# A change to a kernel

A Trainium2 kernel in raw Bass. Each change is traced through the code before it is run; then its result is given, and at the end why.

## The inputs

From the reference program:

~~~python
D_MODEL = 2048
BATCH = 1
SEQ = 256
DEPTH = 1
MEM_LEN = 256
MIX_W = D_MODEL
LRU_W = MIX_W // 4
LRU_BLOCKS = 4
LRU_CONV = 4
LRU_C = 8.0
ML_W = 3 * MIX_W // 8
ML_HEADS = 4
ML_DH = ML_W // ML_HEADS
ML_QKV_BLOCK = 4
ML_CONV = 4
ML_CHUNK = 128
MO_W = MIX_W - LRU_W - ML_W
MO_HEADS = 6
MO_DH = MO_W // MO_HEADS
MOBA_BLOCK = 256
MOBA_TOPK = 3
MOBA_Q_CHUNK = 16
XA_HEADS = 4
XA_DH = 128
XA_W = XA_HEADS * XA_DH
RMS_EPS = 1e-6
LN_EPS = 1e-5
NEG_INF = -1e30
SPLIT_SIZES = (LRU_W, LRU_W, ML_W, ML_W, ML_W, ML_HEADS, ML_HEADS, MO_W, MO_W, MO_W, MO_W)
IN_COLS = sum(SPLIT_SIZES)
SPLIT_POINTS = tuple(int(v) for v in np.cumsum(SPLIT_SIZES)[:-1])
DEPTH_2 = 2
GRID_W = 64
CTX_LEN = 256
N_MIXERS = 2
N_POOL_LAYERS = (DEPTH_2 + N_MIXERS - 1) // N_MIXERS
N_MLA_LAYERS = DEPTH_2 // N_MIXERS
POOL_WIDTH = D_MODEL
POOL_GROUPS = 4
POOL_GROUP_DIM = POOL_WIDTH // POOL_GROUPS
POOL_WINDOWS = (2, 4, 8, 16)
MLA_HEADS = 16
Q_LORA_RANK = 512
KV_LORA_RANK = 512
Q_BLOCK = 128
def setup_inputs(seed=0):
    out = dict(first_inputs(seed))
    for name, value in second_inputs(seed + 1).items():
        if name != "x":
            out[name + "_2"] = value
    return out
def setup_inputs(seed=0):
    import zlib
    import numpy as np
    out = dict(_drawn_inputs(seed))
    spreads = {}
    factors = {'mix_norm_g': 2.87,
     'lru_ba': 8.0,
     'lru_bx': 8.0,
     'ml_conv_b': 5.031,
     'ml_bi': 64.0,
     'ml_norm_g': 7.864,
     'xa_norm_g': 8.0,
     'mem_norm_g': 8.0,
     'ada_b_2': 3.274,
     'pool_b_grp_2': 8.0,
     'mla_q_norm_2': 3.429}
    for name, (base, spread) in spreads.items():
        noise = np.random.default_rng([zlib.crc32(name.encode()), seed]).standard_normal(out[name].shape)
        drawn = base * np.exp(spread * noise) if base else spread * noise
        out[name] = jnp.asarray(drawn.astype(out[name].dtype))
    for name, factor in factors.items():
        out[name] = (out[name] * factor).astype(out[name].dtype)
    return out
~~~

## The kernel

This version passes the check below. Parts that the changes do not touch are left out, as marked.

~~~python
from contextlib import ExitStack
import numpy as np
import concourse.bass as bass
from concourse import mybir
F32 = mybir.dt.float32
F32R = mybir.dt.float32r
ACT = mybir.ActivationFunctionType
ALU = mybir.AluOpType
AX = mybir.AxisListType
P = 128
T = 256
D = 2048
KD = D // P
GW = 512
KC = 4
# ... lines 16 to 18 left out
class Product:
    def __init__(self, name, w, chunks, groups, tiles, seqs, kind, k_groups=1, stride=GW, width=None, pack=None,
                 half=0, src="xs", dest=None, col0=0, korder=None, banks=8):
        self.name, self.w = name, w
        self.chunks = chunks
        self.groups = groups
        self.tiles = tiles
        self.seqs = seqs
        self.kind = kind
        self.stride = stride
        self.width = width or tiles * P
        self.pack = pack
        self.half = half
        self.src = src
        self.dest = dest
        self.col0 = col0
        self.korder = korder or list(range(chunks))
        self.banks = banks
        self.primed = 0
RINGS = {8: [0, 1, 2, 3, 5, 6, 7], 5: [0, 1, 2, 3, 7], 6: [0, 1, 2, 3, 6, 7], 4: [0, 1, 2, 3]}
def plan(steps):
    chunk = tile = turn = 0
    banks = 8
    count = {"dve": 0, "act": 0}
    last = {}
    for p in steps:
# ... lines 45 to 49 left out
        p.bank, p.bank_wait = {}, {}
        if p.banks != banks:
            turn, banks = 0, p.banks
        for i in range(p.groups):
            for n in range(p.tiles):
                if p.banks == 2:
                    bank = 2 * (i % 2) + n // 2
                    count[p.freed] += 1
                    p.bank[i, n], p.bank_wait[i, n] = bank, None if n % 2 else last.get(bank)
# ... lines 59 to 64 left out
                p.bank[i, n], p.bank_wait[i, n] = bank, last.get(bank)
# ... lines 66 to 86 left out
XAK, XAV = 32, 36
CT0 = 16
# ... lines 89 to 94 left out
class Steps:
    def __init__(self, sem, order):
        self.sem, self.order, self.done = sem, {key: n + 1 for n, key in enumerate(order)}, 0
        self.chain = None
    def inc(self, ins, *key):
        self.done += 1
        assert self.order[key] == self.done, (key, self.order[key], self.done)
        ins.then_inc(self.sem, 1)
        if self.chain:
            self.chain.wait_ge(self.sem, self.done)
    def wait(self, eng, *key):
        eng.wait_ge(self.sem, self.order[key])
def build(nc, a, out):
    w_in, w_out = a["w_in"][0], a["w_out"][0]
# ... lines 109 to 115 stand in the diff
    mixa = Product("mixa", w_out, 2, 4, 4, 1, "add1", half=1, dest=0, korder=[0, 1], banks=2)
    mixo = Product("mixo", w_out, 2, 4, 4, 1, "add1", half=1, dest=0, korder=[2, 3], banks=2)
    xq = Product("xq", wq, 4, 1, 4, 1, "root1", dest=40, banks=5)
    xo = Product("xo", wo, 1, 4, 4, 1, "add1", src="ps", dest=0, banks=6)
    pu = [Product(f"pu{g}", pw_in, 4, 1, 4, 2, "copy2", dest=("pool_u", g), col0=g * GW, banks=6) for g in range(4)]
    pg = [Product(f"pg{g}", a["pool_w_grp_2"][0][g], 1, 1, 4, 2, "grp", src="ps", dest=("y", 4 * g), banks=6) for g in range(4)]
    pgate = [Product(f"pgate{g}", pw_in, 4, 1, 4, 2, "gate2", dest=("y", 4 * g), col0=D + g * GW, banks=6) for g in range(4)]
    po = Product("po", pw_out, 4, 4, 4, 2, "gain2", src="mixed", dest=("y", 0), korder=[3, 2, 1, 0], banks=6)
    ckv = Product("ckv", mw_in, 4, 1, 4, 2, "copy2", dest=("y", 4), col0=GW, banks=6)
    kr = Product("kr", mw_in, 4, 1, 1, 2, "copy2", dest=("kr", 0), col0=2 * GW, width=64, pack="twice", banks=6)
    cq = Product("cq", mw_in, 4, 1, 4, 1, "copy1", dest=[32, 34, 36, 38], banks=6)
    GATES = [48 + 2 * k for k in range(8)] + [49 + 2 * k for k in range(8)]
    mg01 = Product("mg01", mw_in, 4, 2, 4, 1, "gate1", dest=GATES[0:8], col0=1088, banks=6)
    mg23 = Product("mg23", mw_in, 4, 2, 4, 1, "gate1", dest=GATES[8:16], col0=1088 + 2 * GW, banks=6)
    Q_SETS = [[44, 45, 46], [71, 72, 73]]
    KV_SETS = [[32, 34, 36, 38], [40, 67, 42, 69]]
    uq = [Product(f"uq{j}", mw_uq, 1, 1, 3, 1, "copy1", half=1, width=384, pack="heads", col0=384 * j, dest=Q_SETS[j % 2], banks=4)
          for j in range(8)]
    ukv = [Product(f"ukv{j}", mw_ukv, 1, 1, 4, 2, "copy2", src="ps", col0=GW * j, dest=KV_SETS[j % 2], banks=4) for j in range(8)]
    mo = Product("mo", mw_out, 4, 4, 2, 1, "token", width=GW, banks=4)
    pool_chain = [pu[3], pu[2], pg[3], pu[1], pg[2], pu[0], pg[1], pgate[3], pg[0], pgate[2], pgate[1], pgate[0], po]
    products = [kv, win_a, win_b, win_c, mixa, mixo, xq, xo] + pool_chain + [cq, mg01, ckv, kr, mg23]
    for j in range(8):
# ... lines 139 to 152 stand in the diff
            n = SPARSE[p].get(key[1:], 0) if p in SPARSE else ada.get(p, 0)
            UNITS[key] = list(range(unit, unit + n))
            unit += n
        if p is cq:
            assert unit == 160
    assert unit == 4 * 48
    ctx = ExitStack()
    with ctx:
# ... lines 161 to 165 left out
        def steps(name, order):
            st = Steps(sem(name), order)
            all_steps.append((name, st))
            return st
        BIG = sb("big", [P, NB, T])
        XS_AT = nc.sbuf_base
        XS = sb("operand", [P, KD, 2, 2 * T], F32R)
# ... lines 173 to 184 left out
        V, place, at = {}, {}, 0
# ... lines 186 to 192 left out
        MODS = sb("modulations", [P, 6, KD])
        SC = sb("silu_c", [P, 2, KD])
        ident = sb("ident", [P, P])
        ones = sb("ones", [P, P])
        RST = sb("rstd", [P, T])
        small = sb("small", [P, 64])
        EPS = small[:, 60:61]
        EPSLN = small[:, 61:62]
        EPSSQ = small[:, 62:63]
        PB = [ctx.enter_context(nc.psum_tensor(f"bank{i}", [P, 512], F32)) for i in range(8)]
        raw_ready = [[sem(f"raw_ready{n}{h}") for h in range(2)] for n in range(2)]
        hi_ready, lo_ready, chunk_done, tile_done = sem("hi_ready"), sem("lo_ready"), sem("chunk_done"), sem("tile_done")
        dve_freed, act_freed = sem("bank_freed_dve"), sem("bank_freed_act")
# ... lines 206 to 213 left out
        tr_done, tr_free = sem("transposed"), sem("transpose_moved")
        hf_ready, xh_ready, xs_ready = sem("normed"), sem("operand_high"), sem("operand_ready")
# ... lines 216 to 222 left out
        def sp_chunk(sp, p, i, j):
            c = p.chunk0 + p.chunks * i + j
            slot = c % 2
            cols = slice(p.col0 + p.stride * i, p.col0 + p.stride * i + p.width)
            for h in range(2):
                if c >= 2:
                    sp.wait_ge(lo_ready, 2 * (c - 2) + h + 1)
                row = (p.korder[j] * KC + 2 * h) * P
                src = p.w[row:row + 2 * P, cols].rearrange("(k p) n -> p k n", p=P)
                sp.dma_start(RAW[:, slot, 2 * h:2 * h + 2, 0:p.width], src).then_inc(raw_ready[slot][h], 16)
# ... lines 233 to 255 left out
        def act_high(act, p, i, j):
            c = p.chunk0 + p.chunks * i + j
            slot = c % 2
            for h in range(2):
                act.wait_ge(raw_ready[slot][h], 16 * (c // 2 + 1))
                if c >= 2:
                    act.wait_ge(chunk_done, 2 * (c - 2) + h + 1)
                ks = slice(2 * h, 2 * h + 2)
                for view in packed(p):
                    ins = nc.scalar.activation(view(HI[:, slot, ks, :], False), view(RAW[:, slot, ks, :], True), ACT.Copy)
                ins.then_inc(hi_ready, 1)
        def dve_low(dve, p, i, j):
            c = p.chunk0 + p.chunks * i + j
            slot = c % 2
            for h in range(2):
                dve.wait_ge(hi_ready, 2 * c + h + 1)
                ks = slice(2 * h, 2 * h + 2)
                for view in packed(p):
                    ins = nc.vector.tensor_sub(view(LO[:, slot, ks, :], False), view(RAW[:, slot, ks, :], True),
                                               view(HI[:, slot, ks, :], False).bitcast(F32))
                ins.then_inc(lo_ready, 1)
# ... lines 277 to 281 left out
        def dest_ap(p, i, n):
# ... lines 283 to 286 left out
            if isinstance(p.dest, tuple):
                where, t0 = p.dest
# ... lines 289 to 301 left out
        def act_evac(act, p, i, only=None):
            for n in range(p.tiles) if only is None else [only]:
                if p.kind == "copy1":
                    wait_tile(act, p, i, n)
                    nc.scalar.activation(dest_ap(p, i, n), PB[p.bank[i, n]][:, 0:T], ACT.Copy).then_inc(act_freed, 1)
                elif p.kind == "copy2":
# ... lines 308 to 310 left out
                    if p.dest[0] == "pool_u":
                        if p.dest[1] < 3:
                            act.wait_ge(split_lo, splits[f"pp{p.dest[1] + 1}"] + n + 1)
                        src = src.rearrange("p (s t) -> p s t", s=2)
                        d = d[:, :, 8:8 + T]
                    nc.scalar.activation(d, src, ACT.Copy).then_inc(act_freed, 1)
                elif p.kind == "grp":
# ... lines 318 to 321 left out
                    nc.scalar.activation(dest_ap(p, i, n), PB[p.bank[i, n]][:, :], ACT.Identity,
                                         bias=PBS[:, k:k + 1], scale=V["pool_s"][:, k:k + 1]).then_inc(act_freed, 1)
                elif p.kind == "gain2":
# ... lines 325 to 328 left out
                    for q in range(2):
                        nc.scalar.activation(d[:, q * T:(q + 1) * T], bank[:, q * T:(q + 1) * T], ACT.Copy,
                                             scale=MODS[:, 4 + q, k:k + 1])
                    if k >= 3:
                        po_dve.wait(act, "s", k - 2)
                    nc.scalar.activation(ACC2 if k == 0 else SQ2[k % 2], bank[:, :], ACT.Square).then_inc(act_freed, 1)
                elif p.kind == "gate1":
                    wait_tile(act, p, i, n)
                    nc.scalar.activation(dest_ap(p, i, n), PB[p.bank[i, n]][:, 0:T], ACT.Sigmoid).then_inc(gate_ready, 1)
                elif p.kind == "gate2":
# ... lines 339 to 343 left out
                    nc.scalar.activation(GT(p, n), PB[p.bank[i, n]][:, :], ACT.Sigmoid).then_inc(gate_ready, 1)
        def dve_evac(dve, p, i, only=None):
            for n in range(p.tiles) if only is None else [only]:
                d = dest_ap(p, i, n)
                if p.kind == "gate1":
                    dve.wait_ge(gate_ready, p.gate0 + p.tiles * i + n + 1)
                    nc.vector.tensor_tensor(d, d, PB[p.bank[i, n]][:, 0:T], ALU.mult).then_inc(dve_freed, 1)
                elif p.kind == "add1":
                    wait_tile(dve, p, i, n | 1 if p.banks == 2 else n)
# ... lines 353 to 359 stand in the diff
                    dve.wait_ge(dve_freed, p.free0 + n + 1)
                    nc.vector.tensor_tensor(d, GT(p, n), d, ALU.mult).then_inc(resid, 1)
        def dve_unit(dve, u):
            part, us = u % 8, u % 2
            dve.wait_ge(ada_loaded[us], 16 * (u // 2 + 1))
            if part == 0 and u >= 8:
                dve.wait_ge(ada_summed, u // 8)
            sides = 2 if u < 160 else 1
            for k in range(2):
                for v in range(sides):
                    if part == 0 and k == 0:
                        ins = nc.vector.tensor_scalar(ACC[:, v], ARAW[:, us, k], SC[:, v, 0:1], None, ALU.mult)
                    else:
                        dve.wait_ge(ada_link, links(u) + sides * k + v + 1 - sides)
                        ins = nc.vector.scalar_tensor_tensor(ACC[:, v], ARAW[:, us, k],
                                                             SC[:, v, 2 * part + k:2 * part + k + 1], ACC[:, v],
                                                             ALU.mult, ALU.add)
                    ins.then_inc(ada_link, 1)
        def dve_ada(dve, p, i, j):
            for u in UNITS[p.name, i, j]:
                dve_unit(dve, u)
# ... lines 381 to 397 left out
        def act_rows(act, turn, slabs):
            act.wait_ge(ada_summed, slabs)
            nc.scalar.activation(ROWS[turn], PB[4][0:48, :], ACT.Copy).then_inc(rows_moved, 1)
# ... lines 401 to 405 left out
        def pool_gate_rows(pool):
            pool.wait_ge(chunk_done, 2 * (mg23.chunk0 + mg23.chunks * mg23.groups))
            for q in range(4):
                bias = a["ada_b_2"][1:2, 2 * D + GW * q:2 * D + GW * (q + 1)]
                gain = a["post_norm_2"][1:2, GW * q:GW * (q + 1)]
                pool.dma_start(GATE_BIAS[q], halves(bias).to_broadcast([P, 2, T])).then_inc(gate_rows_in, 16)
# ... lines 412 to 426 left out
        def pe_block(pe, p, i, j, n, k):
            slot = (p.chunk0 + p.chunks * i + j) % 2
            bank = PB[p.bank[i, n]]
            kk = p.korder[j] * KC + k
            hi, lo = HI[:, slot, k, n * P:(n + 1) * P], LO[:, slot, k, n * P:(n + 1) * P]
            first, last = j == 0 and k == 0, j == p.chunks - 1 and k == KC - 1
# ... lines 433 to 445 left out
        def pe_chunk(pe, p, i, j, slab=None):
            c = p.chunk0 + p.chunks * i + j
            for h in range(2):
                pe.wait_ge(lo_ready, 2 * c + h + 1)
                for n in range(p.tiles):
                    if j == 0 and h == 0:
                        pe_bank(pe, p, i, n)
                    for k in (2 * h, 2 * h + 1):
                        ins = pe_block(pe, p, i, j, n, k)
                    if n == p.tiles - 1:
                        ins.then_inc(chunk_done, 1)
                    elif h == 1 and j == p.chunks - 1:
                        ins.then_inc(tile_done, 1)
            if slab is not None:
                pe_ada(pe, slab)
        def pe_half(pe, p, j, seq, tiles, last):
            c = p.chunk0 + j
            for h in range(2):
                pe.wait_ge(lo_ready, 2 * c + h + 1)
                for n in tiles:
                    if seq and h == 0:
                        pe_bank(pe, p, 0, n)
                    for k in (2 * h, 2 * h + 1):
                        slot, kk = c % 2, p.korder[j] * KC + k
# ... lines 470 to 497 left out
        def slab_after(p, i, j):
            done = [u // 8 for u in UNITS[p.name, i, j] if u % 8 == 7]
            return done[0] if done else None
        def sp_product(sp, p):
            for i in range(p.groups):
                for j in range(p.chunks):
                    sp_chunk(sp, p, i, j)
                    for u in UNITS[p.name, i, j]:
                        sp_unit(sp, u)
        PRIMED = {"front": [win_c], "cross": [xo]}
# ... lines 508 to 515 left out
        def act_product(act, p, former=None, last=True):
            for i in range(p.groups):
                for j in range(p.chunks):
                    if unprimed(p, i, j):
                        act_high(act, p, i, j)
                    if j == 0 and i:
                        act_evac(act, p, i - 1)
                    elif j == 0 and former:
# ... lines 524 to 534 stand in the diff
                for j in range(p.chunks):
                    if i == 0 and ready:
                        ready(pe, j)
                    pe_chunk(pe, p, i, j, slab_after(p, i, j))
        TOKT = {0: 32, 1: 48, 2: 48}
        XDEST = {0: CT0, 1: 0, 2: CT0}
        TURNED_BANK = {0: [5, 6], 1: [5, 6], 2: [6]}
# ... lines 542 to 546 left out
                sp.dma_start(tok(q)[:, :, cols], src[:, cols].rearrange("(a p) f -> p a f", p=P)).then_inc(tok_in[q][part], 16)
        def pe_turn(pe, q, kk):
            n, banks = 8 * q + kk, TURNED_BANK[q]
            pe.wait_ge(tok_in[q][kk // 2], 16)
            if n >= len(banks):
                pe.wait_ge(tr_free, n - len(banks) + 1)
            for s in range(4):
# ... lines 554 to 559 stand in the diff
            d = BIG[:, XDEST[q] + 2 * kk:XDEST[q] + 2 * kk + 2, :].rearrange("p k t -> p (k t)")
            nc.scalar.activation(d, PB[banks[kk % len(banks)]][:, :], ACT.Copy).then_inc(tr_free, 1)
        def src_tiles(n, k, count=1):
            t0, st = n["src"]
            if count == 1:
                return BIG[:, t0 + st * k, :]
            return BIG[:, t0 + st * k:t0 + st * (k + count - 1) + 1:st, :]
        def hf_tile(n, k):
            return BIG[:, n.get("work", HF0) + k % 4, :]
        def act_norm_high(act, n, first=0, last=None):
            for k in range(first, n["nk"] if last is None else last):
                act.wait_ge(hf_ready, n["hf0"] + k + 1)
                if n["shift"] is None:
                    nc.scalar.activation(n["dst"](k, 0), hf_tile(n, k), ACT.Copy).then_inc(xh_ready, 1)
                else:
                    nc.scalar.activation(n["dst"](k, 0), hf_tile(n, k), ACT.Identity, bias=n["shift"](k)).then_inc(xh_ready, 1)
        def dve_operand(dve, n, first, last):
            def low(k):
                dve.wait_ge(xh_ready, n["xh0"] + k + 1)
                hf, hi, lo = hf_tile(n, k), n["dst"](k, 0).bitcast(F32), n["dst"](k, 1)
                if n["shift"] is None:
                    nc.vector.tensor_sub(lo, hf, hi).then_inc(xs_ready, 1)
                else:
                    nc.vector.scalar_tensor_tensor(lo, hf, n["shift"](k), hi, ALU.add, ALU.subtract).then_inc(xs_ready, 1)
# ... lines 584 to 611 left out
        for name, n in norms.items():
            n["rst"] = own.get(name, RST[:, :])
        setup = steps("setup_dve", [("rows",), ("ones",), ("eps",), ("epsln",), ("epssq",), ("pick0",), ("pick1",), ("silu",)])
        sc_act, vec_turned = sem("silu_c_sigmoid"), sem("vectors_turned")
# ... lines 616 to 620 left out
        def dve_setup(dve):
            setup.inc(nc.vector.memset(VROW, 0.0), "rows")
            setup.inc(nc.vector.memset(ones[:, :], 1.0), "ones")
            setup.inc(nc.vector.memset(EPS, RMS_EPS), "eps")
            setup.inc(nc.vector.memset(EPSLN, LN_EPS), "epsln")
            setup.inc(nc.vector.memset(EPSSQ, RMS_EPS * RMS_EPS), "epssq")
# ... lines 627 to 641 stand in the diff
        def pe_front(pe):
            pe.wait_ge(ident_in, 16)
            for kk in range(8):
                pe_turn(pe, 0, kk)
            pe.wait_ge(vec_in[0], 16 * 12)
            pe.wait_ge(vec_in[1], 16 * 12)
# ... lines 648 to 675 stand in the diff
            s = nc.scalar.activation
            act.dma_start(ident[:, :], a["ident"]).then_inc(ident_in, 16)
# ... lines 678 to 712 stand in the diff
                    ins = s(HFX[q % 2][:, k, :], tile(4 * q + k), ACT.Copy, scale=V["mix_g"][:, 4 * q + k:4 * q + k + 1])
                front_act.inc(ins, "gx", q)
# ... lines 715 to 727 stand in the diff
            gained(2)
            gained(3)
            act_high(act, kv, 1, 2)
# ... lines 731 to 737 stand in the diff
                act.dma_start(spare(16 + n)[0:4, :], a["sel"][:, n * T:(n + 1) * T]).then_inc(sel_in, 16)
            act.dma_start(blockmask, a["blockmask"]).then_inc(blocks_in, 16)
            act.dma_start(mlmask, a["mlmask"]).then_inc(mask_in, 16)
            for n, w in enumerate(("ml_wq", "ml_wk", "ml_wv")):
                act.dma_start(MW[:, n], a[w][0].rearrange("(t g) i o -> (g i) t o", g=32)).then_inc(mw_in, 16)
            act_product(act, win_b, former=win_a)
            act_high(act, win_c, 0, 0)
        def dve_front(dve):
# ... lines 746 to 815 stand in the diff
        stages = {"pe": 0, "act": 0, "dve": 0}
        def stage_end(eng, me):
            stages[me] += 1
            eng.drain().then_inc(ends[me], 1)
            for other in ends:
                if other != me:
# ... lines 822 to 824 left out
        def dve_log1p(dve, st, y, t, z, z2, out_):
# ... lines 826 to 828 left out
            st.inc(v.reciprocal(t, t), "rec")
# ... lines 830 to 835 left out
            last = "h17"
            for c in (15, 13, 11, 9, 7, 5, 3):
                st.wait(dve, last)
                last = f"h{c}"
                st.inc(v.scalar_tensor_tensor(t, t, 1.0 / c, z2, ALU.add, ALU.mult), last)
            st.wait(dve, last)
# ... lines 842 to 861 left out
        def dve_conv(dve, st, first, src, dst, w, key):
            first.wait(dve, "c3", key)
            for j in (2, 1, 0):
                s = 3 - j
                if j < 2:
                    st.wait(dve, f"c{j + 1}", key)
# ... lines 868 to 871 left out
        def act_lru_tap(act, b):
            lru_tap.inc(nc.scalar.activation(xc(b), tile(LX + b), ACT.Identity, bias=V["lru_conv_b"][:, b:b + 1],
                                             scale=V["lru_conv_w"][:, 12 + b:13 + b]), "c3", b)
# ... lines 875 to 880 left out
            lru_dve.inc(v.scalar_tensor_tensor(sp4, spz, 2.0, spt, ALU.mult, ALU.add), "sp")
# ... lines 882 to 935 left out
        def act_split(act, name, k, src, dst):
            nc.scalar.activation(dst, src, ACT.Copy).then_inc(split_hi, 1)
# ... lines 938 to 957 left out
        def act_rates(act):
            s = nc.scalar.activation
            mg_dve.wait(act, "bm")
            mg_act.inc(s(rows(25).rearrange("p (c l) -> p c l", c=2), rB.rearrange("p (c l) -> p c l", c=2), ACT.Exp,
                         scale=-1.0), "em")
# ... lines 963 to 1051 left out
        def act_ml_tap(act, i):
            ml_tap.inc(nc.scalar.activation(UCT(i), tile(U + i), ACT.Identity, bias=V["ml_conv_b"][:, i:i + 1],
                                            scale=V["ml_conv_w"][:, 18 + i:19 + i]), "c3", i)
# ... lines 1055 to 1494 left out
        def act_attn(act, A):
# ... lines 1496 to 1502 left out
            for h in range(A.heads):
# ... lines 1504 to 1506 left out
                A.dve.wait(act, "nm", h)
# ... lines 1508 to 1539 left out
                st.inc(v.tensor_scalar(m[:, 0:2], m[:, 0:2], -scale_o, None, ALU.mult), "nm", h)
# ... lines 1541 to 1574 left out
        def pe_moba(pe, c):
# ... lines 1576 to 1610 left out
            if c == 0:
                pe.wait_ge(act_freed, win_c.free0 + 24)
# ... lines 1613 to 1629 left out
        def act_moba(act, c):
# ... lines 1631 to 1635 left out
            def exponentials(h):
                mb_dve.wait(act, "nm", h)
# ... lines 1638 to 1679 left out
                st.inc(v.tensor_scalar(mb_stat(h)[:, 0:2], mb_stat(h)[:, 0:2], -scale_o, None, ALU.mult), "nm", h)
# ... lines 1681 to 1712 left out
        def dve_mods(dve, l, turn):
# ... lines 1714 to 1716 left out
            for w in range(2):
                v.tensor_tensor(four_cols(MODS[:, 2 + w, :]), turned(turn)[:, w, 0:4, :], four_cols(V[f"ada_b{l}"][:, 0:16]), ALU.add).then_inc(md, 1)
                v.tensor_tensor(four_cols(MODS[:, w, :]), turned(turn)[:, w, 4:8, :], four_cols(V[f"ada_b{l}"][:, 16:32]), ALU.add).then_inc(md, 1)
                mdc[0] += 2
                dve.wait_ge(md, mdc[0])
                v.scalar_tensor_tensor(MODS[:, w, :], MODS[:, w, :], 1.0, V[f"pre{l}"], ALU.add, ALU.mult).then_inc(md, 1)
                mdc[0] += 1
        GFS = MODS[:, 4, :]
        def dve_final_gains(dve):
            v = nc.vector
            dve.wait_ge(md, mdc[0])
            v.tensor_tensor(MODS[:, 0, :], MODS[:, 0, :], V["final_g"], ALU.mult).then_inc(md, 1)
            v.tensor_tensor(GFS, V["final_g"], V["final_g"], ALU.mult).then_inc(md, 1)
            mdc[0] += 2
        def dve_gates(dve, l, turn):
# ... lines 1732 to 1734 left out
            for w in range(2):
                v.tensor_tensor(four_cols(MODS[:, 4 + w, :]), turned(turn)[:, w, 8:12, :], four_cols(V[f"ada_b{l}"][:, 32:48]), ALU.add).then_inc(md, 1)
                mdc[0] += 1
                dve.wait_ge(md, mdc[0])
                v.tensor_tensor(MODS[:, 4 + w, :], MODS[:, 4 + w, :], V[f"post{l}"], ALU.mult).then_inc(md, 1)
# ... lines 1740 to 1749 left out
        def pe_mixo(pe):
            def sums(i):
                for n in range(4):
                    mix_act.wait(pe, "s", 4 * i + n)
                    ins = pe.matmul(PB[5][:, 0:T], ones[:, :], SQM[n], start=i == 0 and n == 0, stop=i == 3 and n == 3)
                mix_pe.inc(ins, "s", i)
# ... lines 1756 to 1774 left out
            for j in range(4):
                mix_dve.wait(pe, "l", 4 * j + 3)
                pe_chunk(pe, xq, 0, j)
# ... lines 1778 to 1780 left out
                if j == 2:
                    sums(3)
        def act_mixo(act):
            s = nc.scalar.activation
            def operand(i):
                for n in range(4):
                    k = 4 * i + n
                    act.wait_ge(dve_freed, mixo.free0 + k + 1)
                    mix_act.inc(s(XS[:, k, 0, 0:T], tile(k), ACT.Copy, scale=V["xa_g"][:, k:k + 1]), "h", k)
                    if n == 0 and i:
                        mix_pe.wait(act, "s", i - 1)
                    mix_act.inc(s(SQM[n], tile(k), ACT.Square), "s", k)
            act.wait_ge(split_lo, splits["mo"] + 6)
            sp_turn(act, 2, a["ctx_2"][0])
            for c in range(8):
# ... lines 1796 to 1803 stand in the diff
                if c >= 6:
                    act.wait_ge(tr_free, 24)
                    for q in (2 * c - 12, 2 * c - 11):
                        ctx_act.inc(s(SQK[q], quarter(CT0, q), ACT.Square), "s", q)
                if i and j == 1:
                    operand(i - 1)
# ... lines 1810 to 1815 stand in the diff
                    ctx_act.inc(s(RXC, PB[6][:, 0:T], ACT.Sqrt, bias=EPS, scale=1.0 / D), "r")
                if j == 2:
                    act.wait_ge(chunk_done, 2 * (mixo.chunk0 + 8))
                    act_norm_high(act, norms["pre0c"], 0, 4)
                if j == 3:
                    act_norm_high(act, norms["pre0c"], 4, 8)
                    act.wait_ge(md, MODS0)
                    ctx_act.inc(s(GFS, GFS, ACT.Sqrt, bias=EPS), "gf")
                    mix_pe.wait(act, "s", 3)
                    root_act.inc(s(RST[:, :], PB[5][:, 0:T], ACT.Sqrt, bias=EPS, scale=1.0 / D), "r")
        def dve_mixo(dve):
            v = nc.vector
            def operand(i):
                for n in range(4):
                    k = 4 * i + n
                    mix_act.wait(dve, "h", k)
                    mix_dve.inc(v.scalar_tensor_tensor(XS[:, k, 1, 0:T], tile(k), V["xa_g"][:, k:k + 1],
                                                       XS[:, k, 0, 0:T].bitcast(F32), ALU.mult, ALU.subtract), "l", k)
# ... lines 1834 to 1858 left out
            ctx_dve.wait(dve, "rx")
# ... lines 1860 to 1863 left out
        def pe_xo(pe):
            def sums(i):
                for n in range(4):
                    xo_act.wait(pe, "s", 4 * i + n)
                    ins = pe.matmul(PB[5][:, 0:T], ones[:, :], SQM[n], start=i == 0 and n == 0, stop=i == 3 and n == 3)
                xo_pe.inc(ins, "s", i)
# ... lines 1870 to 1880 left out
        def act_xo(act):
            def squares(i):
                for n in range(4):
                    k = 4 * i + n
                    act.wait_ge(dve_freed, xo.free0 + k + 1)
                    if n == 0 and i:
                        xo_pe.wait(act, "s", i - 1)
                    xo_act.inc(nc.scalar.activation(SQM[n], tile(k), ACT.Square, scale=GFS[:, k:k + 1]), "s", k)
            nc.scalar.activation(small[:, 63:64], EPS, ACT.Sqrt).then_inc(root_table, 1)
# ... lines 1890 to 1921 left out
        PBS = small[:, 0:16]
        edges_in = sem("edge_factors_in")
        def GT(p, n):
            t0 = 32 if p is pgate[3] else 64
# ... lines 1926 to 1934 left out
        def dve_pool(dve, g, n):
# ... lines 1936 to 1953 left out
            last = "el"
            if g:
# ... lines 1956 to 1958 left out
                last = "er"
            st.wait(dve, last, g, n)
# ... lines 1961 to 1975 left out
        def act_gated(act, q):
            last = pg[0] if q == 3 else pgate[0]
            act.wait_ge(chunk_done, 2 * (last.chunk0 + last.chunks))
# ... lines 1979 to 1984 left out
        def act_pools(act):
            former = None
            for p in pool_chain[:-1]:
# ... lines 1988 to 2013 left out
                former = p
# ... lines 2015 to 2026 left out
            nc.scalar.activation(small[:, 63:64], EPS, ACT.Sqrt).then_inc(root_table, 1)
            act_high(act, cq, 0, 0)
            act_evac(act, po, po.groups - 1)
        def dve_pools(dve):
            former = None
            for p in pool_chain[:-1]:
# ... lines 2033 to 2078 left out
                former = p
# ... lines 2080 to 2102 left out
        def pe_pools(pe):
            for p in pool_chain:
# ... lines 2105 to 2107 left out
                if p is po:
                    ready = lambda e, j: e.wait_ge(split_lo, splits[f"py{po.korder[j]}"] + 4)
# ... lines 2110 to 2127 left out
        def dve_po_sum(dve, k):
            if k == 0:
                return
            dve.wait_ge(act_freed, po.free0 + k + 1)
            po_dve.inc(nc.vector.tensor_tensor(ACC2, ACC2, SQ2[k % 2], ALU.add), "s", k)
        yq = lambda s, q: BIG[:, YT0 + 8 * q + s:YT0 + 8 * q + s + 7:2, :]
        four = lambda r: r.unsqueeze(1).to_broadcast([P, 4, T])
# ... lines 2135 to 2142 left out
        def act_latents(act):
# ... lines 2144 to 2189 left out
            for i in range(2):
                for j in range(4):
# ... lines 2192 to 2198 left out
                    if i == 1 and j == 0:
                        act_evac(act, mg23, 0)
                        post_pe.wait(act, "kv")
# ... lines 2202 to 2208 left out
        def dve_latents(dve):
# ... lines 2210 to 2220 left out
            post_act.wait(dve, "rx")
# ... lines 2222 to 2266 left out
        def pe_latents(pe):
            xs = lambda n, k: pe.wait_ge(xs_ready, norms[n]["xs0"] + k)
            def sums(bank, src, c0=0):
                for k in range(4):
                    ins = pe.matmul(PB[bank][:, c0:c0 + T], ones[:, :], BIG[:, src + k, :], start=k == 0, stop=k == 3,
                                    skip_group_check=True)
                return ins
# ... lines 2274 to 2336 left out
        def dve_rope(dve, x, names, key):
# ... lines 2338 to 2340 left out
            st.wait(dve, names[1], *key)
# ... lines 2342 to 2346 left out
        before = lambda j, u, n: divmod(4 * j + u - n, 4)
# ... lines 2348 to 2432 left out
        def act_pairs(act):
            s = nc.scalar.activation
            def exponentials(a, u):
                m = AST[:, 2 * (u % 2):2 * (u % 2) + 2]
                la_dve.wait(act, "nm", a, u)
# ... lines 2438 to 2503 left out
                st.inc(v.tensor_scalar(m[:, 0:1], m[:, 0:1], -mla_scale, None, ALU.mult), "nm", a, u)
# ... lines 2505 to 2656 left out
        def dve_by_gates(dve, i, h):
            end_act.wait(dve, "q", i, h)
            cols = slice(GW * i, GW * (i + 1))
            nc.vector.tensor_tensor(halves(YT[:, h, cols]), halves(PB[mo.bank[i, h]][:, :]), GATE[i], ALU.mult).then_inc(dve_freed, 1)
        def dve_mo(dve):
# ... lines 2662 to 2669 left out
            for h in range(2):
# ... lines 2671 to 2675 left out
                dve.wait_ge(dve_freed, mo.free0 + 7 + h)
# ... lines 2677 to 2726 left out
        def _(dve):
# ... lines 2728 to 2730 left out
            stages_ = dict(front=dve_front, middle=dve_middle,
                           mixo=dve_mixo, cross=lambda e: dve_attn(e, xa_att), xo=dve_xo, latents=dve_latents, pairs=dve_pairs,
# ... lines 2733 to 2777 left out
~~~

## The check

Each version is built for the chip and then run in the instruction-level simulator with its race detector on. The run must end, and the outputs must be finite and agree with the reference within bounds. A version can fail by a data race, a semaphore race, a deadlock, NaN or inf, wrong values, a read of memory that it has not written, or a refusal by the build. The simulator fills memory that was never written with NaN and refuses most reads of bytes that still belong to an earlier tile.

## Change 1, to the kernel above

~~~diff
--- before.py
+++ after.py
@@ -109,7 +109,7 @@
     wq, wkv, wo = a["xa_wq"][0], a["xa_wkv"][0], a["xa_wo"][0]
     pw_in, pw_out = a["pool_w_in_2"][0], a["pool_w_out_2"][0]
     mw_in, mw_out, mw_uq, mw_ukv = a["mla_w_in_2"][0], a["mla_w_out_2"][0], a["mla_w_uq_2"][0], a["mla_w_ukv_2"][0]
-    kv = Product("kv", wkv, 4, 2, 4, 1, "copy1", half=1, dest=XAK, banks=5)
+    kv = Product("kv", wkv, 4, 2, 4, 1, "root1", half=1, dest=XAK, banks=5)
     win_a = Product("win_a", w_in, 4, 6, 4, 1, "copy1", dest=LX)
     win_b = Product("win_b", w_in, 4, 1, 3, 1, "copy1", dest=LX + 24, col0=6 * GW)
     win_c = Product("win_c", w_in, 4, 6, 4, 1, "copy1", dest=MIXED, col0=3336, banks=4)
@@ -139,14 +139,14 @@
         products += [uq[j], ukv[j]]
     products += [mo]
     plan(products)
-    ada = {win_a: 1, xo: 1, po: 2}
+    ada = {win_a: 1, xo: 1}
     ada.update({p: 1 for p in pu})
     ada.update({p: 2 for p in pg + pgate + uq + ukv})
-    SPARSE = {kv: {(0, 2): 1, (0, 3): 1, (1, 0): 1, (1, 1): 1},
-              win_c: {divmod(c, 4): n for c, n in ((3, 1), (7, 1), (8, 1), (9, 1), (10, 2), (11, 1), (12, 1), (15, 1),
+    SPARSE = {win_c: {divmod(c, 4): n for c, n in ((3, 1), (7, 1), (8, 1), (9, 1), (10, 2), (11, 1), (12, 1), (15, 1),
                                                    (21, 2), (22, 2), (23, 1))},
               mixa: {(i, j): 2 if (i, j) in ((0, 0), (3, 1)) else 1 for i in range(4) for j in range(2)},
-              mixo: {(i, j): 2 for i in range(4) for j in range(2)}}
+              mixo: {(i, j): 2 for i in range(4) for j in range(2)},
+              po: {(i, j): 3 if j == 3 else 2 for i in range(4) for j in range(4)}}
     UNITS, unit = {}, 0
     for p in products:
         for key in [(p.name, i, j) for i in range(p.groups) for j in range(p.chunks)]:
@@ -353,7 +353,7 @@
                     nc.vector.tensor_tensor(d, own_half(p, PB[p.bank[i, n]], n), d, ALU.add).then_inc(dve_freed, 1)
                 elif p.kind == "root1":
                     wait_tile(dve, p, i, n)
-                    nc.vector.tensor_tensor(d, PB[p.bank[i, n]][:, 0:T], RST[:, :], ALU.mult).then_inc(dve_freed, 1)
+                    nc.vector.tensor_tensor(d, PB[p.bank[i, n]][:, 0:T], RMEM if p is kv else RST[:, :], ALU.mult).then_inc(dve_freed, 1)
                 elif p.kind == "gate2":
                     dve.wait_ge(gate_ready, p.gate0 + n + 1)
                     nc.vector.tensor_tensor(GT(p, n), GT(p, n), PB[p.bank[i, n]][:, :], ALU.mult).then_inc(dve_freed, 1)
@@ -524,11 +524,13 @@
                         act_evac(act, former, former.groups - 1)
             if last:
                 act_evac(act, p, p.groups - 1)
-        def dve_product(dve, p):
+        def dve_product(dve, p, former=None):
             for i in range(p.groups):
                 for j in range(p.chunks):
                     if unprimed(p, i, j):
                         dve_low(dve, p, i, j)
+                    if former and i == 0 and j == 0:
+                        dve_evac(dve, former, former.groups - 1)
                     dve_ada(dve, p, i, j)
         def pe_product(pe, p, ready=None):
             for i in range(p.groups):
@@ -554,6 +556,11 @@
                 k, h = 2 * kk + s // 2, s % 2
                 ins = pe.transpose(PB[banks[kk % len(banks)]][:, s * P:(s + 1) * P], tok(q)[:, h, k * P:(k + 1) * P], ident[:, :])
             ins.then_inc(tr_done, 1)
+        def dve_turn(dve, q, kk):
+            banks = TURNED_BANK[q]
+            dve.wait_ge(tr_done, 8 * q + kk + 1)
+            d = BIG[:, XDEST[q] + 2 * kk:XDEST[q] + 2 * kk + 2, :].rearrange("p k t -> p (k t)")
+            nc.vector.tensor_copy(d, PB[banks[kk % len(banks)]][:, :]).then_inc(tr_free, 1)
         def act_turn(act, q, kk):
             banks = TURNED_BANK[q]
             act.wait_ge(tr_done, 8 * q + kk + 1)
@@ -627,15 +634,16 @@
             setup.inc(nc.vector.memset(PICK[:, :], 0.0), "pick0")
             setup.wait(dve, "pick0")
             setup.inc(nc.vector.memset(PICK[:, 47:48], 1.0), "pick1")
-        front_pe = steps("front_pe", [("m", q) for q in range(4)] + [("x", q) for q in range(4)])
+        front_pe = steps("front_pe", [("m",), ("x",)])
         root_table = sem("root_table")
-        front_act = steps("front_act_steps", [("m", q) for q in range(4)] + [("rm",)] + [("hm", q) for q in range(4)]
-                          + [("x", q) for q in range(4)] + [("gx", 0), ("gx", 1), ("rx",), ("hx", 0), ("hx", 1), ("gx", 2),
-                          ("gx", 3), ("hx", 2), ("hx", 3)])
-        front_dve = steps("front_dve_steps", [("pv",)] + [("gm", q) for q in range(4)] + [("rm",), ("nm", 0), ("nm", 1),
-                          ("lm", 0), ("lm", 1), ("nm", 2), ("nm", 3), ("lm", 2), ("lm", 3), ("rx",), ("nx", 0), ("nx", 1),
+        RMEM = tile(76)
+        front_act = steps("front_act_steps", [("hm", q) for q in range(4)] + [("m", q) for q in range(4)]
+                          + [("x", q) for q in range(4)] + [("rm",), ("gx", 0), ("gx", 1), ("rx",), ("hx", 0), ("hx", 1),
+                          ("gx", 2), ("gx", 3), ("hx", 2), ("hx", 3)])
+        front_dve = steps("front_dve_steps", [("pv",)] + [("lm", q) for q in range(4)] + [("rm",), ("rx",), ("nx", 0), ("nx", 1),
                           ("lx", 0), ("lx", 1), ("nx", 2), ("lx", 2), ("nx", 3), ("lx", 3)])
-        SQF = [BIG[:, 64:68, :], BIG[:, 68:72, :], BIG[:, 40:44, :], BIG[:, 44:48, :]]
+        SQM_F = [BIG[:, t0:t0 + 4, :] for t0 in (64, 68, 56, 60)]
+        SQX_F = [BIG[:, t0:t0 + 4, :] for t0 in (40, 44, 48, 52)]
         HFX = [BIG[:, 72:76, :], BIG[:, 68:72, :]]
         four_of = lambda t0, q: BIG[:, t0 + 4 * q:t0 + 4 * q + 4, :]
         operand_of = lambda half, q, part: XS[:, 4 * q:4 * q + 4, part, half * T:(half + 1) * T]
@@ -648,28 +656,30 @@
             for b in range(3):
                 ins = pe.transpose(PB[7][:, b * P:(b + 1) * P], VROW[:, b * P:(b + 1) * P], ident[:, :])
             ins.then_inc(vec_turned, 1)
-            def sums(key, q):
-                front_act.wait(pe, key, q)
-                for k in range(4):
-                    ins = pe.matmul(PB[0 if key == "m" else 5][:, 0:T], ones[:, :], SQF[q % 2 if key == "m" else q][:, k, :],
-                                    start=q == 0 and k == 0, stop=q == 3 and k == 3)
-                front_pe.inc(ins, key, q)
+            def sums(key, bank, squares):
+                for q in range(4):
+                    front_act.wait(pe, key, q)
+                    for k in range(4):
+                        ins = pe.matmul(PB[bank][:, 0:T], ones[:, :], squares[q][:, k, :],
+                                        start=q == 0 and k == 0, stop=q == 3 and k == 3)
+                front_pe.inc(ins, key)
             setup.wait(pe, "ones")
-            for q in range(4):
-                sums("m", q)
-            for kk in range(8):
-                pe_turn(pe, 1, kk)
             front_dve.wait(pe, "pv")
+            pe.wait_ge(tr_free, 8)
             for i in range(2):
                 for j in range(4):
                     if i == 0:
                         front_dve.wait(pe, "lm", j)
-                    pe_chunk(pe, kv, i, j, slab_after(kv, i, j))
-                    if (i, j) in ((0, 0), (0, 1)):
-                        if j == 0:
-                            pe.wait_ge(tr_free, 16)
-                        sums("x", 2 * j)
-                        sums("x", 2 * j + 1)
+                    pe_chunk(pe, kv, i, j)
+                    if i == 0 and j < 2:
+                        for kk in range(4 * j, 4 * j + 4):
+                            pe_turn(pe, 1, kk)
+                    if (i, j) == (0, 2):
+                        sums("m", 7, SQM_F)
+                    if (i, j) == (0, 3):
+                        pe.wait_ge(tr_free, 16)
+                        sums("x", 5, SQX_F)
+                        front_act.wait(pe, "rm")
             pe_product(pe, win_a, lambda e, j: front_dve.wait(e, "lx", j))
             pe_product(pe, win_b)
         def act_front(act):
@@ -678,35 +688,38 @@
             load_vectors(act, 0)
             setup.wait(act, "eps")
             s(small[:, 63:64], EPS, ACT.Sqrt).then_inc(root_table, 1)
-            for kk in range(8):
-                act_turn(act, 0, kk)
-                if kk % 2:
-                    q = kk // 2
-                    if q >= 2:
-                        front_pe.wait(act, "m", q - 2)
-                    act.wait_ge(tr_free, kk + 1)
-                    front_act.inc(s(SQF[q % 2], four_of(CT0, q), ACT.Square), "m", q)
+            def memory_high(q):
+                if q == 0:
+                    front_dve.wait(act, "pv")
+                act.wait_ge(tr_free, 2 * q + 2)
+                for k in range(4 * q, 4 * q + 4):
+                    ins = s(XS[:, k, 0, T:2 * T], tile(CT0 + k), ACT.Copy, scale=V["mem_g"][:, k:k + 1])
+                front_act.inc(ins, "hm", q)
+            def squares(key, q):
+                front_act.inc(s(SQM_F[q], four_of(CT0, q), ACT.Square) if key == "m" else s(SQX_F[q], four_of(0, q), ACT.Square),
+                              key, q)
+            memory_high(0)
             act_high(act, kv, 0, 0)
-            front_pe.wait(act, "m", 3)
-            front_act.inc(s(RST[:, :], PB[0][:, 0:T], ACT.Sqrt, bias=EPS, scale=1.0 / D), "rm")
-            for kk in range(2):
+            memory_high(1)
+            act_high(act, kv, 0, 1)
+            memory_high(2)
+            memory_high(3)
+            for kk in range(4):
                 act_turn(act, 1, kk)
+            squares("m", 0)
+            squares("m", 1)
+            act_high(act, kv, 0, 2)
+            for kk in range(4, 8):
+                act_turn(act, 1, kk)
+            squares("m", 2)
+            squares("m", 3)
+            act_high(act, kv, 0, 3)
+            act.wait_ge(tr_free, 16)
             for q in range(4):
-                front_dve.wait(act, "nm", q)
-                front_act.inc(s(operand_of(1, q, 0), four_of(CT0, q), ACT.Copy), "hm", q)
-                if q == 0:
-                    act_high(act, kv, 0, 1)
-                for kk in ((2, 3), (4, 5), (6, 7), ())[q]:
-                    act_turn(act, 1, kk)
-            front_dve.wait(act, "pv")
-            for v, name in enumerate(("c", "c_ctx")):
-                s(SC[:, v, :], V[name], ACT.Sigmoid).then_inc(sc_act, 1)
-            for q in range(4):
-                act.wait_ge(tr_free, 8 + 2 * q + 2)
-                front_act.inc(s(SQF[q], four_of(0, q), ACT.Square), "x", q)
+                squares("x", q)
+            front_pe.wait(act, "m")
+            front_act.inc(s(RMEM, PB[7][:, 0:T], ACT.Sqrt, bias=EPS, scale=1.0 / D), "rm")
             def gained(q):
-                if q == 1:
-                    front_pe.wait(act, "x", 3)
                 if q >= 2:
                     front_dve.wait(act, "lx", q - 2)
                 for k in range(4):
@@ -715,13 +728,13 @@
             def high(q):
                 front_dve.wait(act, "nx", q)
                 front_act.inc(s(operand_of(0, q, 0), HFX[q % 2], ACT.Copy), "hx", q)
-            act_high(act, kv, 0, 2)
+            act_high(act, kv, 1, 0)
             gained(0)
-            act_high(act, kv, 0, 3)
             gained(1)
+            front_pe.wait(act, "x")
             front_act.inc(s(RST[:, :], PB[5][:, 0:T], ACT.Sqrt, bias=EPS, scale=1.0 / D), "rx")
-            act_high(act, kv, 1, 0)
-            act_evac(act, kv, 0)
+            for v, name in enumerate(("c", "c_ctx")):
+                s(SC[:, v, :], V[name], ACT.Sigmoid).then_inc(sc_act, 1)
             high(0)
             high(1)
             act_high(act, kv, 1, 1)
@@ -731,7 +744,7 @@
             high(2)
             high(3)
             act_high(act, kv, 1, 3)
-            act_product(act, win_a, former=kv, last=False)
+            act_product(act, win_a, last=False)
             act.dma_start(LW[:, 0:4], a["lru_wa"][0].rearrange("g i o -> i g o")).then_inc(lw_in, 16)
             act.dma_start(LW[:, 4:8], a["lru_wx"][0].rearrange("g i o -> i g o")).then_inc(lw_in, 16)
             for n in range(2):
@@ -746,70 +759,64 @@
             v, st = nc.vector, front_dve
             four = RST[:, :].unsqueeze(1).to_broadcast([P, 4, T])
             dve_setup(dve)
+            for kk in range(8):
+                dve_turn(dve, 0, kk)
             dve.wait_ge(vec_turned, 1)
             st.inc(v.tensor_copy(PV[:, :], PB[7][:, 0:3 * P]), "pv")
             st.wait(dve, "pv")
-            for q in range(4):
-                front_act.wait(dve, "m", q)
+            def memory_low(q):
+                front_act.wait(dve, "hm", q)
                 for k in range(4 * q, 4 * q + 4):
-                    ins = v.tensor_scalar(tile(CT0 + k), tile(CT0 + k), V["mem_g"][:, k:k + 1], None, ALU.mult)
-                st.inc(ins, "gm", q)
+                    ins = v.scalar_tensor_tensor(XS[:, k, 1, T:2 * T], tile(CT0 + k), V["mem_g"][:, k:k + 1],
+                                                 XS[:, k, 0, T:2 * T].bitcast(F32), ALU.mult, ALU.subtract)
+                st.inc(ins, "lm", q)
+            def normed(q):
+                front_act.wait(dve, "gx", q)
+                st.wait(dve, "rx")
+                st.inc(v.tensor_tensor(HFX[q % 2], HFX[q % 2], four, ALU.mult), "nx", q)
+            def low(q):
+                front_act.wait(dve, "hx", q)
+                st.inc(v.tensor_sub(operand_of(0, q, 1), HFX[q % 2], operand_of(0, q, 0).bitcast(F32)), "lx", q)
+            memory_low(0)
             dve_low(dve, kv, 0, 0)
-            def normed(key, q):
-                if key == "x":
-                    front_act.wait(dve, "gx", q)
-                    st.wait(dve, "rx")
-                else:
-                    st.wait(dve, "rm")
-                x = four_of(CT0, q) if key == "m" else HFX[q % 2]
-                st.inc(v.tensor_tensor(x, x, four, ALU.mult), "n" + key, q)
-            def low(key, q):
-                front_act.wait(dve, "h" + key, q)
-                x, half = (four_of(CT0, q), 1) if key == "m" else (HFX[q % 2], 0)
-                st.inc(v.tensor_sub(operand_of(half, q, 1), x, operand_of(half, q, 0).bitcast(F32)), "l" + key, q)
+            memory_low(1)
+            dve_low(dve, kv, 0, 1)
+            memory_low(2)
+            memory_low(3)
+            dve_low(dve, kv, 0, 2)
+            dve_low(dve, kv, 0, 3)
             front_act.wait(dve, "rm")
-            st.inc(v.reciprocal(RST[:, :], RST[:, :]), "rm")
-            normed("m", 0)
-            normed("m", 1)
-            low("m", 0)
-            dve_low(dve, kv, 0, 1)
-            low("m", 1)
-            normed("m", 2)
-            normed("m", 3)
-            low("m", 2)
-            dve_low(dve, kv, 0, 2)
-            low("m", 3)
+            st.inc(v.reciprocal(RMEM, RMEM), "rm")
+            dve_low(dve, kv, 1, 0)
+            st.wait(dve, "rm")
+            dve_evac(dve, kv, 0)
+            front_act.wait(dve, "rx")
+            st.inc(v.reciprocal(RST[:, :], RST[:, :]), "rx")
+            normed(0)
+            normed(1)
+            dve_low(dve, kv, 1, 1)
+            low(0)
+            low(1)
+            dve_low(dve, kv, 1, 2)
+            normed(2)
+            low(2)
             dve.wait_ge(sc_act, 2)
             setup.inc(v.tensor_tensor(SC[:, :, :], SC[:, :, :], PV[:, CCOL:CCOL + 32].rearrange("p (v k) -> p v k", v=2),
                                       ALU.mult), "silu")
             assert place["c"] == CCOL and place["c_ctx"] == CCOL + 16
+            dve_low(dve, kv, 1, 3)
+            normed(3)
+            low(3)
             setup.wait(dve, "silu")
-            dve_ada(dve, kv, 0, 2)
-            dve_low(dve, kv, 0, 3)
-            dve_ada(dve, kv, 0, 3)
-            front_act.wait(dve, "rx")
-            st.inc(v.reciprocal(RST[:, :], RST[:, :]), "rx")
-            dve_low(dve, kv, 1, 0)
-            normed("x", 0)
-            normed("x", 1)
-            low("x", 0)
-            dve_ada(dve, kv, 1, 0)
-            dve_low(dve, kv, 1, 1)
-            low("x", 1)
-            dve_ada(dve, kv, 1, 1)
-            dve_low(dve, kv, 1, 2)
-            normed("x", 2)
-            low("x", 2)
-            normed("x", 3)
-            low("x", 3)
-            dve_low(dve, kv, 1, 3)
-            dve_product(dve, win_a)
+            dve_product(dve, win_a, former=kv)
             dve_product(dve, win_b)
             dve_low(dve, win_c, 0, 0)
         def sp_front(sp):
             sp_turn(sp, 0, a["mem"][0])
+            sp_chunk(sp, kv, 0, 0)
             sp_turn(sp, 1, a["x"][0])
-            sp_product(sp, kv)
+            for c in range(1, 8):
+                sp_chunk(sp, kv, *divmod(c, 4))
             sp_product(sp, win_a)
             sp_product(sp, win_b)
         ends = {"pe": sem("stage_end_pe"), "act": sem("stage_end_act"), "dve": sem("stage_end_dve")}
@@ -1796,8 +1803,6 @@
                 i, j = divmod(c, 2)
                 if c:
                     act_high(act, mixo, i, j)
-                if c == 7:
-                    act_rows(act, 0, 8)
                 if 2 <= c <= 5:
                     act_turn(act, 2, 2 * c - 4)
                     act_turn(act, 2, 2 * c - 3)
@@ -1810,6 +1815,7 @@
             for j in range(4):
                 act_high(act, xq, 0, j)
                 if j == 0:
+                    act_rows(act, 0, 8)
                     operand(3)
                 if j == 1:
                     ctx_pe.wait(act, "s", 3)
~~~

### Trace

1. The diff, in its order.
   - `kv` becomes kind "root1", so DVE evacuates it, multiplying by `RMEM`.
   - Ada units leave `kv`, and `po` carries 2, 2, 2, 3 per group.
   - `dve_product` gains `former`.
   - `dve_turn` is new and increments `tr_free`.
   - The step lists `front_pe`, `front_act` and `front_dve` are rewritten. `RMEM` is tile 76, and the squares get tiles 64, 68, 56, 60 and 40 to 55.
   - `pe_front` puts the turns of x and the sums (banks 7 and 5) between kv chunks.
   - `act_front` and `dve_front` are reordered.
   - `sp_front` loads kv chunk 0 before x.
   - `act_rows(act, 0, 8)` moves from mixo c == 7 to xq j == 0.

2. Unit totals. win_a 24, win_c 1+1+1+1+2+1+1+1+2+2+1 = 14, mixa 10, mixo 16, xo 4, pu 16, pg 8, pgate 32, po 4·9 = 36. The sum is 160, so `assert unit == 160` holds. uq and ukv add 16 + 16 = 32, giving 192 = 4·48. Unit 63 was in mixo chunk 5 (4+24+14+10 = 52 before mixo). It is now in mixo chunk 7 (48 before mixo), so slab 8 is summed only after that chunk. ACT's `act_rows` now follows `act_high(act, xq, 0, 0)`, which needs only mixo chunk 6 done. No cycle is visible there; the PE consumer's lines are left out.

3. Banks of kv. `RINGS[5]` is [0, 1, 2, 3, 7], so group 0 takes 0, 1, 2, 3 and group 1 takes 7, 0, 1, 2. Does `sums("m", 7, SQM_F)` meet kv in bank 7? It runs after chunk (0,2), and PE then does `front_act.wait(pe, "rm")` before chunk (1,0), so ACT's read of bank 7 is over. The earlier vector transpose in bank 7 is closed by `front_dve.wait(pe, "pv")`. Bank 5 is taken for x after `pe.wait_ge(tr_free, 16)`. Closed.

4. `tr_free` now has two incrementing engines. DVE supplies 1 to 8. ACT's first increment needs `tr_done` 9, and PE turns x only after `pe.wait_ge(tr_free, 8)`. The increments are therefore ordered, and ACT's waits for 2, 4, 6, 8 are met by DVE's alone. Closed.

5. Memory operand. ACT writes `XS[:, k, 0, T:2 * T]` after "pv" and after `tr_free` 2q+2; DVE subtracts after "hm", q. DVE reads CT0 tiles it wrote itself, ordered through ACT's wait and "hm". PE waits "lm", j before chunk j. Both operands are SBUF and the dtypes follow the mixo operand form. Sound.

6. Tile reuse. tok(0) is tiles 32 to 47 and tok(1) 48 to 63. `SQM_F[2]` and `SQM_F[3]` (56 to 63) are written after `act_turn(act, 1, 7)`, which waited `tr_done` 16, so every transpose has read its tokens. The x squares (40 to 55) come later still. `HFX[1]` (68 to 71) overlaps `SQM_F[1]`, but `gained(1)` follows `front_pe.wait(act, "m")`. `RMEM` is written by ACT ("rm"), inverted by DVE, and waited for by `st.wait(dve, "rm")` before `dve_evac(dve, kv, 0)`. Other users of tile 76 are in lines left out.

7. Step orders against the assert in `inc`. ACT emits hm0-3, m0-3, x0-3, rm, gx0, gx1, rx, hx0, hx1, gx2, gx3, hx2, hx3, which equals the list. DVE emits pv, lm0-3, rm, rx, nx0, nx1, lx0, lx1, nx2, lx2, nx3, lx3, which also equals the list. The build's assertions hold.

8. Progress through group 0. PE chunk 0 needs lm0 and `lo_ready` 2. Turns n = 8 to 11 need `tr_free` 7 to 10, and ACT reaches `act_turn(act, 1, 0)` without needing PE's chunk 1. `act_high(act, kv, 0, 2)` needs `chunk_done` 1 and 2, given by chunk 0. `act_high(act, kv, 0, 3)` needs 3 and 4, given by chunk 1. Sums m need m3, which ACT emits before that. ACT's "rm" needs sums m only. All advance.

9. Progress through group 1, first part. ACT: `act_high(act, kv, 1, 0)` (c = 4, `chunk_done` 5 and 6), gx0, gx1, "rx", sigmoids, `high(0)` after nx0, `high(1)` after nx1, then `act_high(act, kv, 1, 1)`. DVE: low c = 4, evacuates group 0 (freeing banks 0 to 2 for PE), rx, nx0, nx1, `dve_low(dve, kv, 1, 1)`, lx0, lx1. ACT's `gained(2)` waits lx0 and `gained(3)` waits lx1; both arrive. `act_high(act, kv, 1, 2)` needs `chunk_done` 9 and 10 from chunk 4, which PE can finish.

10. Last part. Do DVE's moved calls still agree with ACT's order? ACT's context lines are `high(2)`, `high(3)`, `act_high(act, kv, 1, 3)`. DVE's new order after `dve_low(dve, kv, 1, 2)` is `normed(2)`, `low(2)`, the silu product, `dve_low(dve, kv, 1, 3)`, `normed(3)`, `low(3)`. Before the change, `normed("x", 3)` and `low("x", 3)` stood ahead of `dve_low(dve, kv, 1, 3)`.
   - DVE: nx2 is step 12 of `front_dve`. ACT's `high(2)` waits 12 and gives hx2; DVE's `low(2)` is step 13. `sc_act` is already 2, so silu passes.
   - DVE then does `dve.wait_ge(hi_ready, 2 * c + h + 1)` with c = 7, h = 0, so it waits for 15. Chunks 0 to 6 have given 14.
   - ACT is in `high(3)`: `front_dve.wait(act, "nx", q)` with q = 3 waits for step 14. `front_dve` stands at 13.
   - The 15th `hi_ready` comes from `act_high(act, kv, 1, 3)`, after `high(3)` on ACT. The 14th `front_dve` step comes from `normed(3)`, after `dve_low(dve, kv, 1, 3)` on DVE.

11. Can anything else break the loop? `hi_ready` is incremented only in `act_high` among the printed lines, and win_a's first `act_high` comes later on ACT. `front_dve` is incremented only by DVE. The Trainium skill's PSUM page gives the ScalarE and VectorE queues as strict FIFO, so neither engine can pass its blocked instruction. PE stops too, since kv chunk (1,3) wants `lo_ready` 15.

12. Remaining: `dve_product(dve, win_a, former=kv)` evacuates kv group 1 after win_a's first low part, whose `act_high` needs only chunk 6 done; nothing further there. `sp_front` loads all eight kv chunks in order, 0 then 1 to 7.

13. Forecast: bank, tile and unit accounting holds, and the one fault is certain on every schedule. ACT holds for nx3 (step 14 against 13) and DVE for `hi_ready` 15 against 14, each waiting behind the other. The run should stop in the front stage before any output is written.

Verdict before the run: it deadlocks (chance of passing: 3 in 100).

### Result

The version deadlocked.

~~~text
DeadlockException: Deadlock detected!
simulate(): machine quiescent with 43 timeline(s) still parked — deadlock:
  core 0 I-1259: parked on SemWait { wait: SyncWait { sync_type: semaphore, id: 106, ant_name: Some("chunk_done"), wait_mode: sem_ge_imm, wait_value: Some(328), wait_reg: None }, receive_overhead_ns: 8 }
  core 0 I-1400: parked on SemWait { wait: SyncWait { sync_type: semaphore, id: 150, ant_name: Some("front_dve_steps"), wait_mode: sem_ge_imm, wait_value: Some(14), wait_reg: None }, receive_overhead_ns: 8 }
  core 0 I-4443: parked on SemWait { wait: SyncWait { sync_type: semaphore, id: 104, ant_name: Some("hi_ready"), wait_mode: sem_ge_imm, wait_value: Some(15), wait_reg: None }, receive_overhead_ns: 7 }
  core 0 I-96: parked on SemWait { wait: SyncWait { sync_type: semaphore, id: 105, ant_name: Some("lo_ready"), wait_mode: sem_ge_imm, wait_value: Some(15), wait_reg: None }, receive_overhead_ns: 0 }
  core 0 I-9822: parked on SemWait { wait: SyncWait { sync_type: semaphore, id: 105, ant_name: Some("lo_ready"), wait_mode: sem_ge_imm, wait_value: Some(15), wait_reg: None }, receive_overhead_ns: 29 }
[cut]
~~~

## Trying a fix

Step 10 found this: `front_dve_steps` 14 is ACT's wait for ("nx", 3), and `hi_ready` 15 is DVE's in `dve_low(dve, kv, 1, 3)`. Both `lo_ready` 15 waits follow. The repair must emit `normed(3)` before that wait. Restoring DVE's order leaves ACT unchanged. The message is cut.

~~~diff
--- before.py
+++ after.py
@@ -805,7 +805,7 @@
                                       ALU.mult), "silu")
             assert place["c"] == CCOL and place["c_ctx"] == CCOL + 16
-            dve_low(dve, kv, 1, 3)
             normed(3)
             low(3)
+            dve_low(dve, kv, 1, 3)
             setup.wait(dve, "silu")
             dve_product(dve, win_a, former=kv)
~~~

`normed(3)` needs only ("gx", 3), which ACT emits before `high(2)`. Step 14 then releases `high(3)`, `low(3)` gets ("hx", 3), and `act_high(act, kv, 1, 3)` supplies `hi_ready` 15 and 16. The order nx2, lx2, nx3, lx3 still equals the list. The remaining risk lies in what the deadlock hid: other users of tile 76, and left-out consumers of the shifted slabs and of `act_rows(act, 0, 8)`. A pass is likely. Chance of passing: 80 in 100.

The patched version passed the check.

The run confirms that the deadlock is gone and that nothing it hid fails this check. The patched version was not run on a chip. It is a cure: both waits can now be met. Given up is only the early place of `dve_low(dve, kv, 1, 3)`. Moving `act_high(act, kv, 1, 3)` ahead of `high(3)` would also break the cycle, so "The repair must emit `normed(3)` before that wait" is too strong: that is one way of two. The forecast's "needs only" is false: `normed(3)` also has `st.wait(dve, "rx")`, already met.

## Why change 1 failed

The rule that decides the case comes from the code and from the Trainium skill's PSUM page: ScalarE and VectorE queues are strict FIFO, so a blocked wait holds everything behind it.

Before the change, `normed("x", 3)` stood ahead of `dve_low(dve, kv, 1, 3)`, so ("nx", 3) never depended on ACT's high part of that chunk.

By the same FIFO rule and waits, a chip would hang on the failing version (not run).

The trace in hindsight. The trace's forecast was right, and by the real cause. Steps 10, 11 and 13 decided it and hold; the message prints the two awaited values but not the counts reached.

The unit sum recounts to 160, with 14 for `win_c`. Step 3's bank order 7, 0, 1, 2 for group 1 leans on left-out lines of `plan`. Step 2 left the PE consumer of `act_rows` open, and step 6 left other users of tile 76 open; the failing run stopped too early to test the first at all or the second in full. The patched version's pass covers both in the simulator only.

To carry over. When calls are reordered on an in-order engine that exchanges semaphores with others, write the engines' new sequences side by side and check that no wait's increment sits, directly or through further engines, behind a wait for a step that comes after the first wait.
